# A change to a kernel

A Trainium2 kernel in Tile. Each change is traced through the code before it is run; then its result is given, and at the end why.

## The inputs

From the reference program:

~~~python
D_MODEL = 1024
BATCH = 1
SEQ = 1024
DEPTH = 1
DEC_BATCH = 8
DEC_SEQ = 1
PAST_LEN = 1024
PAGE_SIZE = 128
N_HEADS_A = 8
N_KV_A = 2
HEAD_DIM_A = 64
GROUP_A = N_HEADS_A // N_KV_A
IDX_HEADS = 8
IDX_DIM = 64
TOPK_MAX = 256
Q_BLOCK = 128
ROPE_THETA = 500000.0
H_B = 4
DK_B = 128
DV_B = 128
CONV_K = 4
CHUNK = 64
CONV_DIM = 2 * H_B * DK_B + H_B * DV_B
BRANCH_WIDTH = N_HEADS_A * HEAD_DIM_A
D_FF = -(-8 * D_MODEL // (3 * 256)) * 256
NORM_EPS = 1e-6
NEG_INF = -1e30
IN_SIZES = (N_HEADS_A * HEAD_DIM_A, N_KV_A * HEAD_DIM_A, N_KV_A * HEAD_DIM_A,
            IDX_HEADS * IDX_DIM, IDX_DIM, IDX_HEADS,
            CONV_DIM, H_B, H_B, H_B * DV_B, 2 * D_MODEL)
D_IN = sum(IN_SIZES)
kernel_name = 'hybrid_dsa_gated_delta_gated_merge_step'
_drawn_inputs = setup_inputs
def setup_inputs(seed: int = 0) -> dict:
    key = jax.random.key(seed)
    ks = jax.random.split(key, 24)
    n_pages = PAST_LEN // PAGE_SIZE
    n_used = DEC_BATCH * n_pages
    n_pool = n_used + (n_used + 3) // 4
    def nrm(k, shape, scale=1.0):
        return scale * jax.random.normal(k, shape, jnp.float32)
    page_table = jax.random.permutation(ks[0], n_pool)[:n_used].reshape(DEC_BATCH, n_pages).astype(jnp.int32)
    dt = jnp.exp(jax.random.uniform(ks[1], (DEPTH, H_B), jnp.float32, math.log(1e-3), math.log(1e-1)))
    return {
        'x_prompt': nrm(ks[2], (BATCH, SEQ, D_MODEL)),
        'x_sample': nrm(ks[3], (DEC_BATCH, DEC_SEQ, D_MODEL)),
        'cache_k': nrm(ks[4], (DEPTH, n_pool, PAGE_SIZE, N_KV_A, HEAD_DIM_A)),
        'cache_v': nrm(ks[5], (DEPTH, n_pool, PAGE_SIZE, N_KV_A, HEAD_DIM_A)),
        'cache_idx_k': nrm(ks[6], (DEPTH, n_pool, PAGE_SIZE, IDX_DIM)),
        'state_conv': nrm(ks[7], (DEPTH, DEC_BATCH, CONV_K - 1, CONV_DIM)),
        'state_delta': nrm(ks[8], (DEPTH, DEC_BATCH, H_B, DK_B, DV_B), DK_B ** -0.5),
        'page_table': page_table,
        'norm_mix': 1.0 + nrm(ks[9], (DEPTH, D_MODEL), 0.02),
        'w_in': nrm(ks[10], (DEPTH, D_MODEL, D_IN), D_MODEL ** -0.5),
        'q_norm': 1.0 + nrm(ks[11], (DEPTH, HEAD_DIM_A), 0.02),
        'k_norm': 1.0 + nrm(ks[12], (DEPTH, HEAD_DIM_A), 0.02),
        'w_conv': nrm(ks[13], (DEPTH, CONV_K, CONV_DIM), CONV_K ** -0.5),
        'a_log': jnp.log(jax.random.uniform(ks[14], (DEPTH, H_B), jnp.float32, 1.0, 16.0)),
        'dt_bias': dt + jnp.log(-jnp.expm1(-dt)),
        'delta_norm': 1.0 + nrm(ks[15], (DEPTH, DV_B), 0.02),
        'w_branch': nrm(ks[16], (DEPTH, 2, BRANCH_WIDTH, D_MODEL), BRANCH_WIDTH ** -0.5),
        'w_out': nrm(ks[17], (DEPTH, D_MODEL, D_MODEL), D_MODEL ** -0.5),
        'norm_ffn': 1.0 + nrm(ks[18], (DEPTH, D_MODEL), 0.02),
        'w_gate_up': nrm(ks[19], (DEPTH, D_MODEL, 2 * D_FF), D_MODEL ** -0.5),
        'w_down': nrm(ks[20], (DEPTH, D_FF, D_MODEL), D_FF ** -0.5),
    }
def setup_inputs(seed=0):
    import zlib
    import numpy as np
    out = dict(_drawn_inputs(seed))
    spreads = {}
    factors = {'q_norm': 8.0, 'k_norm': 3.111, 'delta_norm': 8.0, 'norm_ffn': 4.067}
    for name, (base, spread) in spreads.items():
        noise = np.random.default_rng([zlib.crc32(name.encode()), seed]).standard_normal(out[name].shape)
        drawn = base * np.exp(spread * noise) if base else spread * noise
        out[name] = __import__('jax').numpy.asarray(drawn.astype(out[name].dtype))
    for name, factor in factors.items():
        out[name] = (out[name] * factor).astype(out[name].dtype)
    return out
~~~

## The kernel

This version passes the check below. Parts that the changes do not touch are left out, as marked.

~~~python
from contextlib import ExitStack
from itertools import islice
import numpy as np
import concourse.bass as bass
import concourse.tile as tile
from concourse import mybir
F32 = mybir.dt.float32
F32R = mybir.dt.float32r
BF = mybir.dt.bfloat16
F16 = mybir.dt.float16
I32 = mybir.dt.int32
AF = mybir.ActivationFunctionType
# ... lines 13 to 16 left out
T = 1032
NT = 9
NCH = 3
CW = 344
# ... lines 21 to 39 left out
class K:
# ... lines 41 to 48 left out
    def run(self, stages=99):
# ... lines 50 to 52 left out
        self.dp, end_d = self.pool("dram", space=DRAM)
# ... lines 54 to 61 left out
        self.wk, end_wk = self.pool("w1")
# ... lines 63 to 69 left out
        self.wk, end_wk = self.pool("w2b")
# ... lines 71 to 144 left out
    def split(self, hi, lo, src):
        self.nc.scalar.activation(hi, src, AF.Copy)
# ... lines 147 to 159 left out
    def consts(self):
        nc, cp, I = self.nc, self.cp, self.I
        self.ident = self.pp.tile([128, 128], F32, name="ident")
        nc.gpsimd.memset(self.ident, 1.0)
        nc.gpsimd.affine_select(self.ident, self.ident, pattern=[[-1, 128]], compare_op=ALU.is_equal, fill=0.0,
# ... lines 165 to 201 left out
    def dup_T(self, nat, n, heads, psum):
# ... lines 203 to 205 left out
        for h in range(heads):
            nc.tensor.transpose(psum[:, h, :n], d[:n, h].rearrange("p a b -> p (a b)"), self.ident[:n, :n])
    def stack_q(self, dst, nat, n, p):
        nc = self.nc
        m = nat.shape[1] // 2
        for j in range(m):
            nc.tensor.transpose(p[:, j, :n], nat[:, 2 * j:2 * j + 2, :].rearrange("p a b -> p (a b)"), self.ident[:n, :n])
        for e, (a, b) in enumerate(((0, 64), (64, 0))):
            nc.scalar.activation(dst[a:a + 64, e::2, :], p[a:a + 64, :m, :n], AF.Copy)
            nc.vector.tensor_tensor(dst[b:b + 64, e::2, :], p[a:a + 64, :m, :n], dst[a:a + 64, e::2, :].bitcast(F32),
                                    op=ALU.subtract)
    def p0_p1(self):
        nc, I, O, wk = self.nc, self.I, self.O, self.wk
# ... lines 219 to 230 left out
        def weights(hl, c0, c1):
            nonlocal raws
            hi, lo = hl
            for k in range(0, 8, 2):
# ... lines 235 to 242 left out
                nc.scalar.activation(h, raw, AF.Copy)
# ... lines 244 to 280 left out
        nc, I, wk = self.nc, self.I, self.wk
# ... lines 282 to 287 left out
        return x
    xs = {}
    def p0(self, i):
        nc, I, wk = self.nc, self.I, self.wk
        r0, n = rows_of(i)
        x = self.xs.pop(i, None)
        if x is None:
            x = self.x_load(i)
        junk = self.fp.tile([128, T], F32, name="st", tag="st", bufs=1).bitcast(BF)[:, 0:1024]
        ss = wk.tile([128, 1], F32, name="ss", bufs=2)
        nc.scalar.activation(junk[:n], x[:n], AF.Square, accum_out=ss[:n])
        nc.vector.tensor_scalar(ss[:n], ss[:n], 1.0 / 1024, EPS, op0=ALU.mult, op1=ALU.add)
        rs = wk.tile([128, 1], F32, name="rs", bufs=2)
        self.rsqrt(rs[:n], ss[:n])
        nc.vector.scalar_tensor_tensor(x[:n], x[:n], rs[:n], self.gmix[:n], op0=ALU.mult, op1=ALU.mult)
        for half in range(2):
            p = self.ptr()
            for j in range(4):
                k = half * 4 + j
                nc.tensor.transpose(p[:, j, :n], x[:n, k * 128:(k + 1) * 128], self.ident[:n, :n])
            ks = slice(half * 4, half * 4 + 4)
            self.split(self.xhi[:, ks, r0:r0 + n], self.xlo[:, ks, r0:r0 + n], p[:, :, :n])
    def idx_proj(self, i, wA, wB):
        nc, wk, O = self.nc, self.wk, self.O
        r0, n = rows_of(i)
        nat = wk.tile([128, 592], F32, name="nat", tag="nat", bufs=2)
        for (wh, wl), c0 in ((wA, 0), (wB, 296)):
            if i < 2 and c0 == 0:
                continue
            p = self.pproj()
            self.mm3(p[:n, :296], [(self.xhi[:, k, r0:r0 + n], self.xlo[:, k, r0:r0 + n], wh[:, k], wl[:, k])
                                   for k in range(8)])
            nc.scalar.activation(nat[:n, c0:c0 + 296], p[:n, :296], AF.Copy)
        nc.vector.tensor_copy(self.ab[:n, i, :], nat[:n, 576:592])
        h0 = 8 if i < 2 else 0
        X = nat[:n, h0 * 64:576].rearrange("p (h d) -> p h d", d=64)
        self.rope(X, n, i, 1, 9 - h0)
        if i == 8:
            nc.sync.dma_start(O['ik_s'][0, :, 0, :], nat[:n, 512:576])
            nc.vector.tensor_copy(self.iqs, nat[:8, 0:576])
            return
        nc.sync.dma_start(O['ik_p'][0, 0, r0:r0 + n, :], nat[:n, 512:576])
        p = self.ptq()
        self.dup_T(nat[:n, None, 512:576], n, 1, p)
        self.split(self.ik2[:, 0, r0:r0 + n], self.ik2[:, 1, r0:r0 + n], p[:, 0, :])
        if i >= 2:
            self.iq2 = wk.tile([128, 8, 128], F32R, name="iq2", tag="iq2", bufs=2)
            self.stack_q(self.iq2, nat[:n, 0:512].rearrange("p (h d) -> p h d", d=64), n, self.ptq())
    def scores(self, i):
        nc, wk = self.nc, self.wk
        nk = 128 * (i + 1)
        ch = [(0, nk)] if nk <= 512 else [(0, nk // 2), (nk // 2, nk)]
        for c0, c1 in ch:
            Sv = self.S[:, self.soff[i] + c0:self.soff[i] + c1]
            for h in range(8):
                p = self.pacc()[:, :c1 - c0]
                lhs = self.iq2[:, h, :]
                nc.tensor.matmul(p, lhs, self.ik2[:, 0, c0:c1], start=True, stop=False)
                nc.tensor.matmul(p, lhs, self.ik2[:, 1, c0:c1], start=False, stop=True)
                r = self.relu[:, 512 * self.relu_n:512 * self.relu_n + c1 - c0]
                self.relu_n = 1 - self.relu_n
                nc.scalar.activation(r, p, AF.Relu, scale=0.125 * 8 ** -0.5)
                w = self.ab[:, i, h:h + 1]
                if h == 0:
                    nc.vector.tensor_scalar(Sv, r, w, 0.0, op0=ALU.mult, op1=ALU.add)
                else:
                    nc.vector.scalar_tensor_tensor(Sv, r, w, Sv, op0=ALU.mult, op1=ALU.add)
        d = self.S[:, self.soff[i] + 128 * i:self.soff[i] + nk]
        nc.gpsimd.affine_select(d, d, pattern=[[-1, 128]], compare_op=ALU.is_ge, fill=NEG, base=0,
                                channel_multiplier=1)
    def dram(self):
        dp = self.dp
        self.d_g = dp.tile([16, 128, T], F32, name="d_g")
        self.d_z = dp.tile([4, 128, T], F32, name="d_z")
        self.d_qT = dp.tile([4, 128, 1024], F32, name="d_qT")
        self.d_kT = dp.tile([4, 128, 1024], F32, name="d_kT")
        self.d_kn = dp.tile([1024, 512], F32, name="d_kn")
        self.d_vn = dp.tile([1024, 512], F32, name="d_vn")
        self.d_qk = dp.tile([128, 8, 4, 128], F32, name="d_qk")
        self.d_D = dp.tile([128, 8, 4, 128], F32, name="d_D")
# ... lines 368 to 373 stand in the diff
        self.d_v = dp.tile([T, 128], F32, name="d_v")
        self.d_s = dp.tile([8, 6, 128], F32, name="d_s")
        self.d_y = dp.tile([8, 128, T], F32, name="d_y")
        self.d_ob = dp.tile([4, 128, T], F32, name="d_ob")
        self.d_x2 = dp.tile([8, 128, T], F32, name="d_x2")
        self.d_act = dp.tile([22, 128, T], F32, name="d_act")
        self.d_oa = dp.tile([8, 64, 1024], F32, name="d_oa")
    def act_out(self, func, dst, m, w_col, pool, tag, bufs):
        nc = self.nc
        st = pool.tile([128, T], F32, name=tag, tag=tag, bufs=bufs)
        self.proj_T(self.wcols(self.I['w_in'][0], w_col), (self.xhi, self.xlo),
                    lambda p, t0, t1: nc.scalar.activation(st[:, t0:t1], p, func))
        nc.sync.dma_start(dst[m], st)
    def w2(self):
        self.gates = iter(range(15, -1, -1))
        self.msk = self.bp.tile([128, 36 * 128], BF, name="msk")
        self.mskS = self.bp.tile([8, 1025], BF, name="mskS", bufs=1)
        self.scratch = self.sp.tile([128, 2048], F32, name="kvb", tag="kvb", bufs=1)
        self.moff = {i: 128 * (i * (i + 1) // 2) for i in range(8)}
        for h in range(4):
            cq = self.u_tile(h)
            ck = self.u_tile(4 + h)
            self.dl_local(h, cq, ck)
            self.gate(next(self.gates))
            if h == 0:
                self.sample_scores()
        self.block_inverse()
        for h in range(4):
            self.u_tile(8 + h)
        self.conv_out()
    def delta_gates(self):
        nc, cp, I = self.nc, self.cp, self.I
        def sm(name, shape=(128, 9, 4)):
            return cp.tile(list(shape), F32, name=name)
        dtb, al = sm("dtb", (128, 4)), sm("al", (128, 4))
        self.bcast_row(dtb, I['dt_bias'], 4)
        self.bcast_row(al, I['a_log'], 4)
        nc.scalar.activation(al, al, AF.Exp)
        x, e, z, w, s = (sm(f"g{j}") for j in range(5))
        bc = lambda t: t[:, None, :].to_broadcast([128, 9, 4])
        a, b = self.ab[:, :, 8:12], self.ab[:, :, 12:16]
        nc.vector.tensor_tensor(x, a, bc(dtb), op=ALU.add)
        nc.scalar.activation(e, x, AF.Abs)
        nc.scalar.activation(e, e, AF.Exp, scale=-1.0)
        nc.vector.tensor_scalar(z, e, 2.0, None, op0=ALU.add)
        nc.vector.reciprocal(z, z)
        nc.vector.tensor_tensor(z, z, e, op=ALU.mult)
        nc.vector.tensor_tensor(w, z, z, op=ALU.mult)
        nc.vector.tensor_scalar(s, w, 1.0 / 15, None, op0=ALU.mult)
        for d in (13, 11, 9, 7, 5, 3):
            nc.vector.scalar_tensor_tensor(s, s, 1.0 / d, w, op0=ALU.add, op1=ALU.mult)
        nc.vector.scalar_tensor_tensor(s, s, 1.0, z, op0=ALU.add, op1=ALU.mult)
        nc.vector.tensor_scalar(x, x, 0.0, None, op0=ALU.max)
        nc.vector.scalar_tensor_tensor(s, s, 2.0, x, op0=ALU.mult, op1=ALU.add)
        self.g = sm("g")
        nc.vector.scalar_tensor_tensor(self.g, s, -1.0, bc(al), op0=ALU.mult, op1=ALU.mult)
        self.beta = sm("beta")
        nc.scalar.activation(self.beta, b, AF.Exp, scale=-1.0)
        nc.vector.tensor_scalar(self.beta, self.beta, 1.0, None, op0=ALU.add)
        nc.vector.reciprocal(self.beta, self.beta)
        tri = cp.tile([128, 128], F32, name="tri")
        nc.gpsimd.memset(tri, 1.0)
        nc.gpsimd.affine_select(tri, tri, pattern=[[1, 128]], compare_op=ALU.is_ge, fill=0.0, base=0,
                                channel_multiplier=-1)
        ones = self.pp.tile([128, 128], F32, name="ones")
        nc.gpsimd.memset(ones, 1.0)
        self.ones = ones
        g8 = self.g[:, 0:8, :].rearrange("p n h -> p (n h)")
        p = self.ptr().rearrange("p a b -> p (a b)")
        nc.tensor.matmul(p[:, 0:32], tri, g8, start=True, stop=True)
        nc.tensor.matmul(p[:, 32:64], ones, g8, start=True, stop=True)
        self.G = sm("G", (128, 32))
        Gl = sm("Gl", (128, 32))
        nc.vector.tensor_copy(self.G, p[:, 0:32])
        nc.vector.tensor_copy(Gl, p[:, 32:64])
        self.kdec, self.eGl, self.eG = sm("kdec", (128, 32)), sm("eGl", (128, 32)), sm("eG", (128, 32))
        nc.vector.tensor_tensor(self.kdec, Gl, self.G, op=ALU.subtract)
        nc.scalar.activation(self.kdec, self.kdec, AF.Exp)
        nc.scalar.activation(self.eGl, Gl, AF.Exp)
        nc.scalar.activation(self.eG, self.G, AF.Exp)
# ... lines 454 to 456 left out
    def decays(self):
        nc = self.nc
        p = self.ptr()
        nc.tensor.transpose(p[:32, 0, :], self.G, self.ident)
        GT = self.wk.tile([128, 592], F32, name="nat", tag="nat", bufs=2)[:32, 0:128]
        nc.scalar.activation(GT, p[:32, 0, :], AF.Copy)
        nc.sync.dma_start(self.d_G, GT)
        G = self.G.rearrange("p (n h) -> p n h", h=4)
        for h in range(4):
            D = self.wk.tile([128, 1024], F32, name="x", tag="x", bufs=2).rearrange("p (n c) -> p n c", n=8)
# ... lines 467 to 473 left out
    def conv_consts(self):
        nc, cp, wk, I = self.nc, self.cp, self.wk, self.I
# ... lines 476 to 478 left out
        for q in range(3):
# ... lines 480 to 483 left out
            for j in range(4):
                m = 4 * q + j
                nc.tensor.transpose(p[:, 28 * m:28 * m + 28], wc[:, 128 * j:128 * j + 128], self.ident[:28, :28])
# ... lines 487 to 490 left out
    def u_tile(self, m):
        nc, wk, I = self.nc, self.wk, self.I
# ... lines 493 to 496 left out
        def evac(p, t0, t1):
            nc.scalar.activation(us[:, 3 + t0:3 + t1], p, AF.Copy)
        self.proj_T(self.wcols(I['w_in'][0], 1352 + 128 * m), (self.xhi, self.xlo), evac)
        nc.vector.tensor_copy(self.ulast[:, :, m], us[:, 3 + 1021:3 + T])
        nc.scalar.activation(c, us[:, 3:1027], AF.Copy, scale=wt(3))
# ... lines 502 to 509 left out
        for half in range(2):
            p = self.ptr()
            for j in range(4):
                n = half * 4 + j
                nc.tensor.transpose(p[:, j, :], c[:, 128 * n:128 * n + 128], self.ident)
            hs = slice(4 * half, 4 * half + 4)
            if kind < 2:
                sq = self.sm.tile([128, 4, 128], F32, name="sq", tag="sq", bufs=2)
                nc.scalar.activation(sq, p, AF.Square)
                nc.vector.tensor_reduce(self.ssq[:, kind, hs], sq, axis=AX.X, op=ALU.add)
            if kind > 0:
                nc.scalar.activation(cn[:, hs], p, AF.Copy)
        if kind > 0:
            dst = (self.d_kn, self.d_vn)[kind - 1].rearrange("(n p) c -> p n c", p=128)
            nc.sync.dma_start(dst[:, :, 128 * h:128 * h + 128], cn)
        return c
    def dl_local(self, h, cq, ck):
        nc, wk, cp = self.nc, self.wk, self.cp
        Bt = wk.tile([128, T], F32, name="st", tag="st", bufs=3)[:, 0:1024].rearrange("p (n d) -> p n d", d=128)
        qk = self.sm.tile([128, 2, 4, 128], F32, name="qk", tag="qk", bufs=1)
        D, pk = [], []
        for half in range(2):
            D.append(self.sm.tile([128, 4, 128], F32, name="D", tag="D", bufs=2))
            nc.sync.dma_start(D[half], self.d_D[:, 4 * half:4 * half + 4, h, :])
            pq = self.ptx()
            pk.append(self.ptx())
            for j in range(4):
                n = half * 4 + j
                kc = ck[:, 128 * n:128 * n + 128]
                nc.tensor.matmul(pq[:, j, :], kc, cq[:, 128 * n:128 * n + 128], start=True, stop=True)
                nc.tensor.matmul(pk[half][:, j, :], kc, kc, start=True, stop=True)
            nc.vector.tensor_tensor(qk[:, half], pq, D[half], op=ALU.mult)
        nc.sync.dma_start(self.d_qk[:, :, h, :], qk.rearrange("p e n c -> p (e n) c"))
        v = self.ssq.rearrange("p a n -> p (a n)")
        nc.vector.tensor_scalar(v, v, EPS, None, op0=ALU.add)
        r = cp.tile([128, 2, 8], F32, name="rqk", tag="rqk", bufs=2)
        self.rsqrt(r.rearrange("p a n -> p (a n)"), v)
        rk = r[:, 1]
        al, ri = self.alpha[:, :, h], self.rinv[:, :, h]
        nc.vector.tensor_tensor(ri, rk, self.ssq[:, 1], op=ALU.mult)
        nc.vector.tensor_tensor(al, rk, rk, op=ALU.mult)
        nc.vector.tensor_tensor(al, al, self.beta[:, 0:8, h], op=ALU.mult)
        nc.vector.tensor_scalar(self.rq[:, :, h], r[:, 0], 128 ** -0.5, None, op0=ALU.mult)
        nc.vector.tensor_tensor(self.egrq[:, :, h], self.rq[:, :, h],
                                self.eG.rearrange("p (n h) -> p n h", h=4)[:, :, h], op=ALU.mult)
        for n in range(8):
            nc.vector.scalar_tensor_tensor(Bt[:, n, :], pk[n // 4][:, n % 4, :], self.alpha[:, n, h:h + 1], D[n // 4][:, n % 4, :],
                                           op0=ALU.mult, op1=ALU.mult)
        for b in range(4):
            s = slice(32 * b, 32 * b + 32)
            nc.sync.dma_start(self.d_b[b, :, h].rearrange("n i c -> i n c"), Bt[s, :, s])
        nc.sync.dma_start(self.d_Bt[:, :, h, :], Bt)
    def conv_out(self):
        nc, wk, O = self.nc, self.wk, self.O
        t = self.tkp.tile([128, 12, 8], F32, name="cst", bufs=1)
        w = lambda j: self.wcT[:, :, j:j + 1].to_broadcast([128, 12, 8])
        st = self.wcT[:, :, 4:28].rearrange("p m (b j) -> p j m b", j=3)
        nc.vector.tensor_tensor(self.cS, self.ulast[:, 3:11, :].rearrange("p t m -> p m t"), w(3), op=ALU.mult)
        for j in range(3):
            nc.vector.tensor_tensor(t, st[:, j], w(j), op=ALU.mult)
            nc.vector.tensor_tensor(self.cS, self.cS, t, op=ALU.add)
        nc.scalar.activation(self.cS, self.cS, AF.Silu)
        p = self.ptr()
        nc.tensor.transpose(p[:36, 0, :], self.ulast[:, 0:3, :].rearrange("p a b -> p (a b)"), self.ident)
        nc.tensor.transpose(p[:96, 1, :], self.ulast[:, 3:11, :].rearrange("p a b -> p (a b)"), self.ident)
        t = self.sm.tile([128, 4, 128], F32, name="nq", tag="nq", bufs=2)[:96, 0:2]
        nc.vector.tensor_copy(t[:36, 0], p[:36, 0])
        nc.vector.tensor_copy(t[:, 1], p[:96, 1])
        nc.sync.dma_start(O['conv_p'][0, 0].rearrange("j (m c) -> (j m) c", c=128), t[:36, 0])
        for b in range(8):
            nc.sync.dma_start(O['conv_s'][0, b, 2].rearrange("(m c) -> m c", c=128), t[12 * b:12 * b + 12, 1])
    def block_inverse(self):
        nc, wk = self.nc, self.wk
        B = wk.tile([128, T], F32, name="c", tag="c", bufs=4)[:, 0:1024].rearrange("p (i c) -> p i c", c=32)
        U = wk.tile([128, T], F32, name="c", tag="c", bufs=4)[:, 0:1024].rearrange("p (i c) -> p i c", c=32)
        nc.sync.dma_start(B.rearrange("p i c -> p (i c)"), self.d_b.rearrange("b n h i c -> (b n h) (i c)"))
        nc.gpsimd.memset(U, 1.0)
        nc.gpsimd.affine_select(U, U, pattern=[[-1, 32], [1, 32]], compare_op=ALU.is_equal, fill=0.0, base=0,
                                channel_multiplier=0)
        t = self.scratch[:, 1600:1856]
        for j in range(31, 0, -1):
            w = 32 - j
            tv = t[:, :j * w].rearrange("p (a b) -> p a b", a=j)
            nc.vector.tensor_tensor(tv, B[:, 0:j, j:j + 1].to_broadcast([128, j, w]),
# ... lines 594 to 599 stand in the diff
            self.gq = self.cp.tile([128, 2, 64], F32, name="gqk")
            self.bcast_row(self.gq[:, 0], I['q_norm'], 64)
            self.bcast_row(self.gq[:, 1], I['k_norm'], 64)
        t_sb = self.fp.tile([128, T], F32, name="st", tag="st", bufs=1)
        self.proj_T(self.wcols(I['w_in'][0], 128 * m), (self.xhi, self.xlo),
                    lambda p, t0, t1: nc.scalar.activation(t_sb[:, t0:t1], p, AF.Copy))
        nat = wk.tile([128, 8, 128], F32, name="nq", tag="nq", bufs=1)
        for half in range(2):
            p = self.ptq()
            for j in range(4):
                n = 4 * half + j
                nc.tensor.transpose(p[:, j, :], t_sb[:, 128 * n:128 * n + 128], self.ident)
            nc.scalar.activation(nat[:, 4 * half:4 * half + 4], p, AF.Copy)
        p = self.ptq()
        nc.tensor.transpose(p[:8, 0, :], t_sb[:, 1024:T], self.ident)
        ns = self.fp.tile([128, CW], F32, name="gs", tag="gs", bufs=3)[:8, 0:128]
        nc.scalar.activation(ns, p[:8, 0, :], AF.Copy)
        nc.sync.dma_start(self.d_s[:, m], ns)
        def rows(d):
            return d[0:1024].rearrange("(i p) c -> p i c", p=128)
        if m < 5:
            nv = nat.rearrange("p i (h d) -> p (i h) d", d=64)
            self.head_norm(nv, 128, [(slice(0, 16), m // 4)], "ss8")
            self.rope(nv, 128, 0, 8, 2)
        if m < 4:
            nc.sync.dma_start(rows(self.d_q)[:, :, 128 * m:128 * m + 128], nat)
        else:
            nc.sync.dma_start(rows((self.d_k, self.d_v)[m - 4]), nat)
            nc.sync.dma_start(rows(O[('k_p', 'v_p')[m - 4]][0, 0].rearrange("t g d -> t (g d)")), nat)
        if m == 3:
            natS = wk.tile([128, 8, 128], F32, name="nq", tag="nq", bufs=1)[:8]
            nc.sync.dma_start(natS[:, 0:6], self.d_s)
            nv = natS[:, 0:5].rearrange("p i (h d) -> p (i h) d", d=64)
            self.head_norm(nv, 8, [(slice(0, 8), 0), (slice(8, 10), 1)], "ss8")
            self.rope(nv, 8, 8, 1, 10)
            nc.sync.dma_start(self.d_q[1024:T], natS[:, 0:4])
            for a, d in (('k_s', self.d_k), ('v_s', self.d_v)):
                src = natS[:, 4 if a == 'k_s' else 5]
                nc.sync.dma_start(d[1024:T], src)
                nc.sync.dma_start(O[a][0, :, 0].rearrange("t g d -> t (g d)"), src)
    def head_norm(self, nv, n, gains, tag):
        nc, g = self.nc, nv.shape[1]
        ss = self.cp.tile([128, 2, 16], F32, name=tag, tag=tag, bufs=2)
        for a in range(0, g, 8):
            b = min(a + 8, g)
            sq = self.wk.tile([128, 8, 64], F32, name="sq", tag="sq", bufs=1)[:n, :b - a]
            nc.scalar.activation(sq, nv[:, a:b], AF.Square)
            nc.vector.tensor_reduce(ss[:n, 0, a:b], sq, axis=AX.X, op=ALU.add)
        nc.vector.tensor_scalar(ss[:n, 0, :g], ss[:n, 0, :g], 1.0 / 64, EPS, op0=ALU.mult, op1=ALU.add)
        self.rsqrt(ss[:n, 1, :g], ss[:n, 0, :g], "rstq")
        nc.vector.tensor_tensor(nv, nv, ss[:n, 1, :g, None].to_broadcast([n, g, 64]), op=ALU.mult)
        for h, r in gains:
            v = nv[:, h]
            nc.vector.tensor_tensor(v, v, self.gq[:n, r, None, :].to_broadcast([n, v.shape[1], 64]), op=ALU.mult)
    def select(self, views, pool, act=()):
        nc = self.nc
        m = len(views)
        def sm(name, dt=I32):
            return pool.tile([128, 8], dt, name=name, tag=name, bufs=2)[:, :m]
        F, C, M, cnt, lim = sm("thr"), sm("cand"), sm("acc"), sm("cnt", F32), sm("lim", F32)
        sc = self.scratch.bitcast(BF)
        junk, junka = sc[:, 0:1025], sc[:, 1026:2051]
        nc.vector.memset(cnt, 0.0)
        for j, (s, _) in enumerate(views):
            nc.vector.memset(lim[:, j:j + 1], float(s.shape[1] - (512 if j in act else 256)))
        def descend(thr):
            for j, (s, _) in enumerate(views):
                r, n = s.shape
                if j in act:
                    nc.scalar.activation(junka[:r, :n], s, AF.Sign, scale=-1.0, bias=thr[:r, j:j + 1],
                                         accum_out=cnt[:r, j:j + 1])
                else:
                    nc.vector.tensor_scalar(junk[:r, :n], s, thr[:r, j:j + 1], 0.0, op0=ALU.is_lt, op1=ALU.add,
                                            accum_out=cnt[:r, j:j + 1])
            nc.vector.tensor_tensor(M, cnt, lim, op=ALU.is_le)
        nc.vector.memset(C, 0)
        descend(C.bitcast(F32))
        nc.vector.tensor_scalar(F, M, -1.0, None, op0=ALU.add)
        for bit in range(30, -1, -1):
            nc.vector.tensor_scalar(C, F, 1 << bit, None, op0=ALU.bitwise_xor)
# ... lines 680 to 715 left out
    def topk(self):
# ... lines 717 to 724 left out
        for i in range(2, 8):
            nk = 128 * (i + 1)
            views.append((self.S[:, self.soff[i]:self.soff[i] + nk], self.msk[:, self.moff[i]:self.moff[i] + nk]))
        views.append((self.Ss, self.mskS))
        self.select(views, self.tkp, (4, 5, 6))
    def scan(self):
# ... lines 731 to 733 left out
        self.up, end_u = self.pool("blocks")
        self.wk, end_dl = self.pool("delta")
# ... lines 736 to 739 left out
        self.wk, self.rp = self.qp, True
# ... lines 741 to 813 left out
        self.wk, self.end_sa = self.pool("sample", side="right")
# ... lines 815 to 833 left out
    def load_oa(self, tiles, pool, c0, c1):
        raws = [self.stage[:, T + CW * j:T + CW * j + CW] for j in range(2)]
        raws.append(pool.tile([128, CW], F32, name="raw", tag="raw", bufs=1))
# ... lines 837 to 860 left out
    def pd(self, tag="pd"):
        return self.ps.tile([128, 4, 128], F32, name=tag, tag=tag, bufs=1 if tag == "po" else 2)
    def load_kv(self):
        nc, sp, tk = self.nc, self.sp, self.tkp
        self.k2 = sp.tile([128, 4224], F32R, name="k2", tag="S", bufs=1)[:, 0:4096].rearrange("p (g e t) -> p g e t", g=2, e=2)
        self.v2 = sp.tile([128, 2048], F32R, name="v2", tag="kvb", bufs=1).rearrange("p (j g d) -> p j g d", j=8, g=2)
        for j in range(0, 8, 2):
            kn = tk.tile([128, 4, 128], F32, name="kvn", tag="kvn", bufs=1).rearrange("p (a g) d -> p a g d", g=2)
            r = slice(128 * j, 128 * j + 256)
            src = self.d_k[r].rearrange("(a p) (g d) -> p a g d", p=128, g=2)
            for e in range(2):
                for a in range(2):
                    nc.sync.dma_start(kn[:, a, :, 64 * e:64 * e + 64], src[:, a])
            p = self.ptq()
            for a in range(2):
                for g in range(2):
                    nc.tensor.transpose(p[:, 2 * g + a, :], kn[:, a, g], self.ident)
            self.split(self.k2[:, :, 0, r], self.k2[:, :, 1, r], p.rearrange("p (g a) t -> p g (a t)", a=2))
        for j in range(0, 8, 4):
            vn = tk.tile([128, 4, 128], F32, name="kvn", tag="kvn", bufs=1)
            nc.sync.dma_start(vn, self.d_v[128 * j:128 * j + 512].rearrange("(a p) c -> p a c", p=128))
            vn = vn.rearrange("p a (g d) -> p a g d", d=64)
            self.split(self.v2[:, j:j + 4, :, 0:64], self.v2[:, j:j + 4, :, 64:128], vn)
    def att_scores(self, i, g, P):
        nc, ap = self.nc, self.ap
        t0, nk = 128 * i, 128 * (i + 1)
        if g == 0:
            self.qn = ap.tile([128, 512], F32, name="qn", tag="qn", bufs=1)
            nc.sync.dma_start(self.qn, self.d_q[t0:t0 + 128])
        q2 = ap.tile([128, 4, 128], F32R, name="q2", tag="q2", bufs=2)
        self.stack_q(q2, self.qn[:, 256 * g:256 * g + 256].rearrange("p (h d) -> p h d", d=64), 128, self.pT())
        ch = [(0, nk)] if nk <= 512 else [(0, nk // 2), (nk // 2, nk)]
        m0 = self.moff[i]
        st = ap.tile([128, 2, 2, 4], F32, name="st", tag="st", bufs=3)
        ng, sm = st[:, 0], st[:, 1, 0]
        def score(j):
            P[j] = ap.tile([128, T], F32, name="P", tag="P", bufs=8)
            for c, (a, b) in enumerate(ch):
                p = self.pL()[:, :b - a]
                nc.tensor.matmul(p, q2[:, j, :], self.k2[:, g, 0, a:b], start=True, stop=False)
                nc.tensor.matmul(p, q2[:, j, :], self.k2[:, g, 1, a:b], start=False, stop=True)
                nc.vector.tensor_tensor_reduce(P[j][:, a:b], p, self.msk[:, m0 + a:m0 + b], -0.125,
                                               3e38 if c == 0 else ng[:, 0, j:j + 1], ALU.add, ALU.min,
                                               ng[:, c, j:j + 1])
        def exp(j):
            nc.scalar.activation(P[j][:, :nk], P[j][:, :nk], AF.Exp, scale=-1.0, bias=ng[:, len(ch) - 1, j:j + 1],
                                 accum_out=sm[:, j:j + 1])
        def norm(j):
            if j in RECIP:
                v = sm[:, j:j + RECIP[j]]
                nc.vector.reciprocal(v, v)
            if j in NORM_ACT:
                nc.scalar.activation(P[j][:, :nk], P[j][:, :nk], AF.Copy, scale=sm[:, j:j + 1])
            else:
                nc.vector.tensor_scalar(P[j][:, :nk], P[j][:, :nk], sm[:, j:j + 1], None, op0=ALU.mult)
        for f, j in ORDER:
            (score, exp, norm)[f](j)
            yield
    def att_out(self, i, g, P):
        nc, ap = self.nc, self.ap
        t0 = 128 * i
        if g == 0:
            self.oT = ap.tile([128, 4, 128], F32, name="oT", tag="oT", bufs=1)
        pv = self.pv()
        for s in range(i + 1):
            p = self.pT()
            for j in range(4):
                nc.tensor.transpose(p[:, j, :], P[j][:, 128 * s:128 * s + 128], self.ident)
            ph = ap.tile([128, 512], F32R, name="ph", tag="ph", bufs=2)
            pl = ap.tile([128, 512], F32R, name="pl", tag="pl", bufs=2)
            self.split(ph, pl, p.rearrange("p a b -> p (a b)"))
            nc.tensor.matmul(pv, self.v2[:, s, g, :], ph, start=(s == 0), stop=False)
            nc.tensor.matmul(pv, self.v2[:, s, g, :], pl, start=False, stop=(s == i))
            yield
        a, b = (0, 64) if g == 0 else (64, 0)
        tmp = ap.tile([128, 4, 128], F32, name="pvt", tag="pvt", bufs=1)
        pv4 = pv.rearrange("p (a b) -> p a b", a=4)
        nc.scalar.activation(tmp[a:a + 64], pv4[b:b + 64], AF.Copy)
        nc.vector.tensor_tensor(self.oT[a:a + 64], pv4[a:a + 64], tmp[a:a + 64], op=ALU.add)
        nc.sync.dma_start(self.d_oa[4 * g:4 * g + 4, :, t0:t0 + 128].rearrange("j d t -> d j t"), self.oT[a:a + 64])
    def dl_setup(self):
        nc, wk, cp = self.nc, self.wk, self.cp
        self.dn = cp.tile([128, 1], F32, name="dn")
        nc.sync.dma_start(self.dn, self.I['delta_norm'].rearrange("a c -> c a"))
        self.Ub, self.Bo = [], []
        for j in range(2):
            u = self.up.tile([128, 4, 128], F32, name=f"Ub{j}", bufs=1)
            b = self.up.tile([128, 4, 128], F32, name=f"Bo{j}", bufs=1)
            nc.gpsimd.memset(u, 0.0)
# ... lines 950 to 972 stand in the diff
        P1 = wk.tile([128, 4, 128], F32, name="P1", tag="P1", bufs=1)
        nc.scalar.activation(P1, p, AF.Copy)
        p = self.pd("pi")
        for h in range(4):
            nc.tensor.matmul(p[:, h], P1[:, h], Ub[:, h], start=True, stop=True)
        U = wk.tile([128, 4, 128], F32, name="U1", tag="U1", bufs=2)
        nc.vector.tensor_tensor(U, Ub, p, op=ALU.subtract)
        p = self.pd("pi")
        for h in range(4):
            nc.tensor.transpose(p[:64, h, 0:64], U[0:64, h, 0:64], self.ident[:64, :64])
        T1 = wk.tile([64, 4, 64], F32, name="T1", tag="T1", bufs=1)
        nc.scalar.activation(T1, p[:64, :, 0:64], AF.Copy)
        p = self.pd("pi")
        for h in range(4):
            nc.tensor.matmul(p[:64, h, 0:64], Bt[:, h, :], T1[:, h], start=True, stop=True)
        P2 = wk.tile([128, 4, 64], F32, name="P2", tag="P2", bufs=1)
        nc.vector.tensor_copy(P2[64:128], p[:64, :, 0:64])
        p = self.pd("pi")
        for h in range(4):
            nc.tensor.matmul(p[:64, h, 0:64], P2[64:128, h], U[64:128, h, 64:128], start=True, stop=True)
        nc.scalar.activation(U[0:64, :, 64:128], p[:64, :, 0:64], AF.Copy, scale=-1.0)
        return U
    def dl_chunk(self, n):
        nc, wk = self.nc, self.wk
        r = slice(128 * n, 128 * n + 128)
        def load(name, src):
            t = wk.tile([128, 4, 128], F32, name=name, tag=name, bufs=1 if name in ("qk", "zs") else 2)
            nc.sync.dma_start(t, src)
            return t
        kT = load("kT", self.d_kT[:, :, r].rearrange("h p t -> p h t"))
        qT = load("qT", self.d_qT[:, :, r].rearrange("h p t -> p h t"))
        kn = load("kn", self.d_kn[r].rearrange("p (h d) -> p h d", h=4))
        vn = load("vn", self.d_vn[r].rearrange("p (h d) -> p h d", h=4))
        qk = load("qk", self.d_qk[:, n])
        zs = load("zs", self.d_z[:, :, r].rearrange("h p t -> p h t"))
        U = self.dl_inverse(n)
        St = self.St
        col = lambda t, h: t[:, 4 * n + h:4 * n + h + 1]
        c3 = lambda t, h: t[:, n, h:h + 1]
        for h in range(4):
            nc.scalar.activation(kn[:, h], kn[:, h], AF.Copy, scale=col(self.kdec, h))
            nc.scalar.activation(vn[:, h], vn[:, h], AF.Copy, scale=c3(self.rinv, h))
        X = vn
        if n:
            p = self.pd()
            for h in range(4):
                nc.tensor.matmul(p[:, h], kT[:, h], St[:, h], start=True, stop=True)
            for h in range(4):
                nc.vector.scalar_tensor_tensor(X[:, h], p[:, h], col(self.neg_eG, h), vn[:, h], op0=ALU.mult, op1=ALU.add)
        p = self.pd()
        for h in range(4):
            nc.tensor.matmul(p[:, h], U[:, h], X[:, h], start=True, stop=True)
        V = wk.tile([128, 4, 128], F32, name="V", tag="V", bufs=1)
        nc.vector.tensor_tensor(V, p, self.alpha[:, n, :, None].to_broadcast([128, 4, 128]), op=ALU.mult)
        p = self.pd()
        for h in range(4):
            nc.tensor.matmul(p[:, h], kn[:, h], V[:, h], start=True, stop=True)
        Sn = wk.tile([128, 4, 128], F32, name="S", tag="S", bufs=2)
        if n:
            for h in range(4):
                nc.vector.scalar_tensor_tensor(Sn[:, h], St[:, h], col(self.eGl, h), p[:, h], op0=ALU.mult, op1=ALU.add)
        else:
            nc.vector.tensor_copy(Sn, p)
        o = wk.tile([128, 4, 128], F32, name="o", tag="o", bufs=1)
        if n:
            p = self.pd()
            for h in range(4):
                nc.tensor.matmul(p[:, h], qT[:, h], St[:, h], start=True, stop=True)
            for h in range(4):
                nc.scalar.activation(o[:, h], p[:, h], AF.Copy, scale=c3(self.egrq, h))
        p = self.pd()
        for h in range(4):
            nc.tensor.matmul(p[:, h], qk[:, h], V[:, h], start=True, stop=True)
        for h in range(4):
            if n:
                nc.vector.scalar_tensor_tensor(o[:, h], p[:, h], c3(self.rq, h), o[:, h], op0=ALU.mult, op1=ALU.add)
            else:
                nc.vector.tensor_scalar(o[:, h], p[:, h], c3(self.rq, h), None, op0=ALU.mult)
        self.St = Sn
        self.o_norm(o, zs, slice(128 * n, 128 * n + 128), 128)
    def o_norm(self, o, zs, cols, n):
# ... lines 1054 to 1060 left out
        p = self.pd("po")
        nc.vector.tensor_tensor(o[:n], o[:n], ss[:n, 1, :, None].to_broadcast([n, 4, 128]), op=ALU.mult)
        for h in range(4):
            nc.tensor.transpose(p[:, h, :n], o[:n, h], self.ident[:n, :n])
# ... lines 1065 to 1067 left out
    def sample_consts(self):
# ... lines 1069 to 1079 left out
        for p in range(4):
            ix = self.pp.tile([128, 1], I32, name=f"pidx{p}")
            nc.vector.scalar_tensor_tensor(ix, pt[:, p:p + 1], 8.0, subf, op0=ALU.mult, op1=ALU.add)
            self.pidx.append(ix)
        eye8 = self.ident[0:8, 0:8]
# ... lines 1085 to 1109 left out
    def sample_scores(self):
        nc, wk, I = self.nc, self.wk, self.I
# ... lines 1112 to 1115 left out
        for q in range(2):
            dup = self.sm.tile([128, 4, 128], F32, name="sq", tag="sq", bufs=2).rearrange("p a (b c) -> p a b c", b=2)[:8]
            nc.vector.tensor_copy(dup, iq[:, 4 * q:4 * q + 4, None, :].to_broadcast([8, 4, 2, 64]))
            for j in range(4):
                h = 4 * q + j
                nc.tensor.transpose(p[:, 8 * h:8 * h + 8], dup[:, j].rearrange("p a b -> p (a b)"), self.ident[:8, :8])
# ... lines 1122 to 1129 left out
        for q in range(4):
# ... lines 1131 to 1133 left out
            for half in range(2):
                p = self.ptr()
                for j in range(4):
                    r = 2 * (4 * half + j)
                    nc.tensor.transpose(p[:, j, :], ig[:, r:r + 2, :].rearrange("p a b -> p (a b)"), self.ident)
                nc.scalar.activation(ikT[:, 4 * half:4 * half + 4, :], p, AF.Copy)
# ... lines 1140 to 1144 left out
        for par in range(2):
# ... lines 1146 to 1148 left out
            nc.scalar.activation(dst, p[:8].rearrange("b (rp row) -> b rp row", rp=8), AF.Copy)
# ... lines 1150 to 1156 left out
    def sample_attend(self, mg):
        nc, wk, I = self.nc, self.wk, self.I
# ... lines 1159 to 1167 left out
        for j in range(4):
            nc.tensor.transpose(p[:, 8 * j:8 * j + 8], qp[:, j].rearrange("p a b -> p (a b)"), self.ident[:8, :8])
        nc.tensor.transpose(p[:, 32:40], ks, self.ident[:8, :8])
# ... lines 1171 to 1189 left out
        for q in range(4):
            kg = wk.tile([128, 16, 128], F32, name="kvg", tag="kvg", bufs=3)
            self.gather(kg.rearrange("p r d -> p (r d)"), I['cache_k'], q)
            for half in range(2):
                kT = wk.tile([128, 8, 128], F32, name="kTp", tag="kTp", bufs=1)
                for c in range(2):
                    yield
                    p = self.ptq()
                    for j in range(4):
                        nc.tensor.transpose(p[:, j, :], kg[:, 8 * half + 4 * c + j, :], self.ident)
                    nc.scalar.activation(kT[:, 4 * c:4 * c + 4, :], p, AF.Copy)
# ... lines 1201 to 1227 left out
        for half in range(2):
            yield
            p = self.ptq().rearrange("p a b -> p (a b)")
            for j in range(8):
                nc.tensor.transpose(p[:64, 64 * j:64 * j + 64], P[:, 8 * half + j, :], self.ident[:64, :64])
# ... lines 1233 to 1238 left out
        nc.tensor.transpose(p[:8, 0:64], Pn.to_broadcast([64, 8]), self.ident[:64, :64])
# ... lines 1240 to 1253 left out
        for q in range(4):
            nc.tensor.transpose(o[:, 16 * q:16 * q + 16], oS[:, q], self.ident[:16, :16])
        ov = o[:, 0:64].rearrange("p (b h) -> p h b", h=8)
        for h in range(8):
            hi, lo = (t[64 * (h % 2):64 * (h % 2) + 64, 1024:T] for t in self.oa[h // 2])
            src = ov[64 * (h // 4):64 * (h // 4) + 64, h]
            nc.scalar.activation(hi, src, AF.Copy)
            nc.vector.tensor_tensor(lo, src, hi.bitcast(F32), op=ALU.subtract)
    def sample_delta(self):
        nc, wk, I, O, cp = self.nc, self.sd, self.I, self.O, self.cp
# ... lines 1264 to 1291 left out
        tt(gd, self.ident[:8, None, 0:8].to_broadcast([8, 8, 8]),
# ... lines 1293 to 1331 left out
        nc.tensor.transpose(p[:32, 128:256], kr, self.ident)
        nc.tensor.transpose(p[:32, 256:384], kS, self.ident)
# ... lines 1334 to 1340 left out
        for h in range(4):
            for half in range(2):
# ... lines 1343 to 1345 left out
                tt(um, kv[:, 1:2, :].to_broadcast([32, 4, 128]),
                   self.ident[:32, c:c + 4, None].to_broadcast([32, 4, 128]), op=ALU.mult)
# ... lines 1348 to 1354 left out
    def x_T(self, half):
        nc, I = self.nc, self.I
        for i in range(NT):
# ... lines 1358 to 1362 left out
            for j in range(4):
                nc.tensor.transpose(p[:, j, :n], x[:n, 128 * j:128 * j + 128], self.ident[:n, :n])
            nc.scalar.activation(self.x2h[half][:, :, r0:r0 + n], p[:, :, :n], AF.Copy)
    def w45(self):
# ... lines 1367 to 1370 left out
        wk, end_wk = self.pool("stage")
        rs = self.stage[:, 0:T]
        self.x2h.append(xp.tile([128, 4, T], F32, name="x21", bufs=1))
# ... lines 1374 to 1445 left out
    def prepare(self, s, pool, H, gf, x2, b12=None):
# ... lines 1447 to 1456 left out
        for c in range(2):
            p = self.pproj()
            for j in range(3):
                i = 3 * c + j
                nc.tensor.transpose(p[:, n * j:n * j + n], r[:, i:i + 1].to_broadcast([n, 128]), self.ident[:n, :n])
            nc.scalar.activation(sqa[:, QT * c:QT * c + QT], p[:, 0:QT], AF.Copy)
# ... lines 1463 to 1509 left out
    def gate_up(self, f, halves, H, ex, ops=None):
# ... lines 1511 to 1531 left out
        U = {}
# ... lines 1533 to 1536 left out
        def product(src, x, t, first):
            a = operand(src)
            made.append(a)
# ... lines 1540 to 1548 left out
        def part(tag, p=None):
            t = ex.tile([128, QT], F32, name=tag, tag=tag, bufs=2)
            if p is not None:
                nc.scalar.activation(t, p, AF.Copy)
            return t
        product(lambda: A12, "B21", "B", True)
        product(lambda: A11, "B11", "A", True)
        for s in halves:
            add(0, s, 0, part("E", ps["A", s]), ps["B", s])
# ... lines 1558 to 1560 left out
        for s in halves:
            U[s] = part("U", ps["A", s])
            e = part("E")
            nc.vector.tensor_tensor(e, U[s], ps["D", s], op=ALU.add)
            add(1, s, 1, e, ps["F", s])
        if one:
            ps["D", s], U2 = bank("B"), e
        product(lambda: mix(S[3], A12, S[2]), "B22", "D", one)
        for s in halves:
            add(0, s, 1, U2 if one else U[s], ps["D", s])
        product(lambda: A22, "T4", "F", False)
        for s in halves:
            t = slice(HALF * s, HALF * s + HALF)
            add(1, s, 0, U[s], ps["F", s])
# ... lines 1575 to 1590 left out
        wk, end_wk = self.pool("yo")
# ... lines 1592 to 1611 left out
    def store_y(self, m, x2, wk):
        nc, O = self.nc, self.O
        cs = slice(128 * m, 128 * m + 128)
        for q in range(3):
            i0, ni, n = 4 * q, (4, 4, 1)[q], (128, 128, 8)[q]
            p = self.ptr()
            for j in range(ni):
                r0 = 128 * (i0 + j)
                nc.tensor.transpose(p[:n, j, :], x2(m)[:, r0:r0 + n], self.ident)
            y = wk.tile([128, ni, 128], F32, name="yo", tag=f"yo{ni}", bufs=2)
            nc.scalar.activation(y[:n, :ni], p[:n, :ni], AF.Copy)
# ... lines 1623 to 1656 left out
~~~

## The check

Each version is built for the chip and then run in the instruction-level simulator with its race detector on. The run must end, and the outputs must be finite and agree with the reference within bounds. A version can fail by a data race, a semaphore race, a deadlock, NaN or inf, wrong values, a read of memory that it has not written, or a refusal by the build. The simulator fills memory that was never written with NaN and refuses most reads of bytes that still belong to an earlier tile. Tile gives a tile its slot at its first write; tiles of one tag take their slots in the order in which the code first writes them, while other ready work may be reordered; a deadlock over slots is found when the kernel is built. The race detector takes semaphore waits and drains, with what follows from them, as order. Queue order serves between TensorE's matmuls and transposes, except in the row-tile case below; on another engine it does not order a compute instruction's write after an earlier compute instruction's read, whatever the distance. It also counts as data races, when nothing orders them, two engines on one PSUM bank and 32-partition quadrant, reads included; two matmuls from different row tiles of one tiling mode into one bank and quadrant; and two Pool instructions in which different Q7 cores both read or both write the same 16 partitions, the cores being counted from each operand's start partition. A wait on an engine's compute instruction covers its earlier compute instructions. Most reads of SBUF or PSUM bytes last written under another tensor's name are refused, padding included.

## Change 1, to the kernel above

~~~diff
--- before.py
+++ after.py
@@ -368,6 +368,7 @@
         self.d_G = dp.tile([32, 128], F32, name="d_G")
         self.d_Bt = dp.tile([128, 8, 4, 128], F32, name="d_Bt")
         self.d_b = dp.tile([4, 8, 4, 32, 32], F32, name="d_b")
+        self.d_ut = dp.tile([4, 8, 4, 32, 32], F32, name="d_ut")
         self.d_u = dp.tile([4, 8, 4, 32, 32], F32, name="d_u")
         self.d_q = dp.tile([T, 512], F32, name="d_q")
         self.d_k = dp.tile([T, 128], F32, name="d_k")
@@ -594,6 +595,8 @@
                                     U[:, j:j + 1, j:32].to_broadcast([128, j, w]), op=ALU.mult)
             nc.vector.tensor_tensor(U[:, 0:j, j:32], U[:, 0:j, j:32], tv, op=ALU.subtract)
         nc.sync.dma_start(self.d_u.rearrange("b n h i c -> (b n h) (i c)"), U.rearrange("p i c -> p (i c)"))
+        nc.scalar.activation(B, U.rearrange("p i c -> p c i"), AF.Copy)
+        nc.sync.dma_start(self.d_ut.rearrange("b n h i c -> (b n h) (i c)"), B.rearrange("p i c -> p (i c)"))
     def qkv(self, m):
         nc, wk, I, O = self.nc, self.wk, self.I, self.O
         if m == 4:
@@ -950,23 +953,21 @@
             nc.gpsimd.memset(b, 0.0)
             self.Ub.append(u)
             self.Bo.append(b)
+        self.T0 = self.up.tile([128, 4, 128], F32, name="T0", bufs=1)
+        nc.gpsimd.memset(self.T0, 0.0)
         self.St = None
     def dl_inverse(self, n):
         nc, wk = self.nc, self.wk
-        Ub, Bo = self.Ub[n % 2], self.Bo[n % 2]
+        Ub, Bo, T0 = self.Ub[n % 2], self.Bo[n % 2], self.T0
         for b in range(4):
             s = slice(32 * b, 32 * b + 32)
+            nc.sync.dma_start(T0[s, :, s], self.d_ut[b, n].rearrange("h i c -> i h c"))
             nc.sync.dma_start(Ub[s, :, s], self.d_u[b, n].rearrange("h i c -> i h c"))
         for b in (0, 2):
             s, d = slice(32 * b, 32 * b + 32), slice(32 * b + 32, 32 * b + 64)
             nc.sync.dma_start(Bo[s, :, d], self.d_Bt[s, n, :, d])
         Bt = wk.tile([64, 4, 64], F32, name="Btl", tag="Btl", bufs=1)
         nc.sync.dma_start(Bt, self.d_Bt[0:64, n, :, 64:128])
-        p = self.pd("pi")
-        for h in range(4):
-            nc.tensor.transpose(p[:, h], Ub[:, h], self.ident)
-        T0 = wk.tile([128, 4, 128], F32, name="T0", tag="T0", bufs=1)
-        nc.scalar.activation(T0, p, AF.Copy)
         p = self.pd("pi")
         for h in range(4):
             nc.tensor.matmul(p[:, h], Bo[:, h], T0[:, h], start=True, stop=True)
~~~

### Trace

1. The hunks in order.
 - Hunk 1: `dram()` gains `self.d_ut`, shape [4, 8, 4, 32, 32] F32, a DRAM tile under its own name, between `d_b` and `d_u`.
 - Hunk 2: the end of `block_inverse` gains a ScalarE Copy from a permuted view of `U` into `B` (tag "c", bufs=4), and a sync DMA from `B` to `d_ut`.
 - Hunk 3a: `dl_setup` gains `self.T0`, [128, 4, 128] F32, in pool `up`, bufs=1, with a Pool memset to 0.
 - Hunk 3b: `dl_inverse` takes `T0` from `self.T0` and gains four DMAs from `d_ut[b, n]` into its diagonal blocks.
 - Hunk 3c: one `pd("pi")` PSUM tile, four PE transposes, the `wk` tile "T0" and its ScalarE evacuation are removed.

2. Index check of the transposed copy. `U` is [128, 32, 32] viewed as p, i, c. `U.rearrange("p i c -> p c i")` gives an input whose element [p, a, b] is U[p, b, a]; its free steps are 1 over a and 32 over b. The output `B` has element [p, a, b] at 32a + b. So B[p, a, b] = U[p, b, a]. With a=0, b=31: B[p, 0, 31] = U[p, 31, 0], which is 0 in an upper triangular block. With a=31, b=0: B[p, 31, 0] = U[p, 0, 31], the top right corner. That is the per-block transpose. The shapes agree at [128, 32, 32], and dim 0 steps one row on both sides, as the Trainium skill's SBUF page requires of an engine operand. Both are F32 in SBUF, which ScalarE may read and write. There is no overlap within one tile: `B` and `U` are two tiles of tag "c".

3. Is all of `U` written when the copy reads it? `nc.gpsimd.memset(U, 1.0)` covers all 1024 columns of the view, the `affine_select` turns every 32x32 block into an identity, and the loop j=31..1 subtracts `tv` from U[:, 0:j, j:32]. At j=31 one element changes per partition; at j=16, 16x16=256; at j=1, 31. The last VectorE subtract writes U[:, 0:1, 1:32]. The copy reads the whole of `U` after it, so it gets a read-after-write wait on VectorE; a wait on one compute instruction of an engine covers its earlier compute instructions.

4. Does the write to `B` destroy anything still needed? `B` is loaded by `nc.sync.dma_start(B...` from `d_b`, and its readers are the VectorE multiplies with `B[:, 0:j, j:j + 1]`, the last at j=1. That multiply precedes the last subtract on VectorE, and step 3's wait lies behind both. The load into `B` itself was awaited by the first multiply at j=31. So write-after-read and write-after-write both have a semaphore path. No later printed line reads the old `B`. The copy and the DMA `U` -> `d_u` only read `U` together, which is no conflict. The order of `B` against its outgoing DMA is a ScalarE-to-sync dependency on the same tile, tracked by Tile.

5. Slots of tag "c". Assuming `u_tile` allocates its `c` from this tag (those lines are left out), the loop h=0..3 makes eight tiles through `u_tile` (0 to 7), `B` and `U` come after them, then `u_tile(8)` to `u_tile(11)`. With four slots, `B` and `U` hold two while they are in use, and a later tile, such as that of `u_tile(10)`, can take the slot of `B` once it is released. That release now also waits for the copy and the DMA to `d_ut`. Can this close a cycle? The copy waits for the VectorE chain, the chain waits for the load from `d_b` and for the `memset` and `affine_select` on `U`, and `d_b` is written in `dl_local` for h=0..3, all earlier. Neither the copy nor the DMA waits for anything from `u_tile(10)`. The slot is released later, never withheld.

6. The DRAM round trip. The write is `self.d_ut.rearrange("b n h i c -> (b n h) (i c)")`: 4*8*4 = 128 rows of 1024, partition p = 32b + 4n + h. `B` holds the same row order, since it was loaded with the same rearrangement of `d_b`. The read `self.d_ut[b, n].rearrange("h i c -> i h c")` is [32, 4, 32] and the destination `T0[s, :, s]` is [32, 4, 32]. For b=0, n=0 it reads rows 0..3; for b=2, n=3 rows 76..79; for b=3, n=7 rows 124..127. Every byte read was written by the one DMA in `block_inverse`, under the name `d_ut`. The write comes from `w2`; the read follows it in the scan, and a tile of `dp` carries its dependency, so the read waits for the write's completion semaphore. This matters because the skill's DMA page says two DMAs on one queue are not ordered by it.

7. Does the new `T0` equal the removed one? The old tile was the transpose of the whole 128x128 `Ub[:, h]`, whose off-diagonal blocks are zero from the memset and whose diagonal blocks are U. The transpose has the transposed blocks on the diagonal at the same places and zeros elsewhere. The new tile has memset zeros outside and `d_ut` blocks, U transposed by step 2, inside. The DMAs touch only T0[32b:32b+32, :, 32b:32b+32], so the zeros persist across all eight chunks. The F32 copy passes values unchanged, Copy with no scale. Values agree.

8. First fill of `T0`. The Pool memset writes the whole tile in `dl_setup`, starting at partition 0 like its neighbours on `u` and `b`, and on different tiles. The n=0 DMAs write into blocks after it, a Pool-to-DMA write-after-write on a tracked tile. The matmul `nc.tensor.matmul(p[:, h], Bo[:, h], T0[:, h]...)` reads all 128 columns; it depends on the memset for the zeros and on the four DMAs for the blocks. Nothing read is unwritten.

9. Reuse of `T0` with one buffer: can chunk n+1's DMA overwrite it under chunk n's matmuls? At n=0 four matmuls h=0..3 read it. At n=1, `nc.sync.dma_start(T0[s, :, s], ...)` writes the same bytes through the same tile, so Tile gives it a wait on those PE reads. The same holds from n=3 to n=4 and from 6 to 7. The DMA-to-DMA overwrite is ordered through the matmul, which waited for the earlier DMA. Unlike `Ub`, this costs prefetch only.

10. Could the wait stall the sync queue in a cycle? The n+1 DMA waits for chunk n's four matmuls, which need `Bo` and `T0` of chunk n; both are DMAs earlier in code. Those matmuls also need a "pi" PSUM tile, freed by evacuations from chunk n-1 that need no DMA of chunk n+1. No back edge appears.

11. Removed block. "pi" has two buffers; the printed part of the function used five after the removed one (P1, U, T1, P2, final). Each is written by PE and evacuated by ScalarE or VectorE before its slot rotates, so losing one shifts the parity only. The first product now waits for the `T0` DMAs instead of the ScalarE copy. The old `Ub` transposes were readers of `Ub`; the remaining readers `matmul(..., P1[:, h], Ub[:, h])` and `tensor_tensor(U, Ub, p...)` still wait for the `Ub` DMAs themselves.

12. Space. `T0` is 4*128*4 = 2048 bytes per partition; `blocks` grows by that and `delta` shrinks by it. The two pools are opened on adjacent lines in `scan`, so their sum is unchanged while both live. Their ends are in left-out lines, and the growth is small.

13. Weighing. No fault survived. The riskiest new access is the DMA into the single `T0` for chunk n+1 beside chunk n's matmuls; it is closed because `self.T0` is one pool tile whose PE readers Tile makes the DMA wait for. Second is the ScalarE overwrite of `B`, closed by its dependency on the final VectorE subtract. What is left is the unprinted pool ends. The forecast is a pass.

Verdict before the run: it passes the check (chance of passing: 90 in 100).

### Result

The version passed the check. It also gave the right result on a Trainium2 chip.

## Why change 1 passed

A near version was refused by the build:

~~~text
ValueError: Not enough space for pool "delta" with 39 kb per partition, max_allocated=0 in MemoryType.SB. There was 37.46875 kb per partition left
  Pool allocated at kernel.py:48
  line 1656, in kernel: K(ctx, tc, I, O).run()
  line 86, in run: end_p()
  line 48, in <lambda>: return cm.__enter__(), (lambda: cm.__exit__(None, None, None))
~~~

From that version to this one:

~~~diff
--- before.py
+++ after.py
@@ -946,5 +946,5 @@
         self.dn = cp.tile([128, 1], F32, name="dn")
         nc.sync.dma_start(self.dn, self.I['delta_norm'].rearrange("a c -> c a"))
-        self.Ub, self.Bo, self.T0 = [], [], []
+        self.Ub, self.Bo = [], []
         for j in range(2):
             u = self.up.tile([128, 4, 128], F32, name=f"Ub{j}", bufs=1)
@@ -954,11 +954,10 @@
             self.Ub.append(u)
             self.Bo.append(b)
-            t = self.up.tile([128, 4, 128], F32, name=f"T0{j}", bufs=1)
-            nc.gpsimd.memset(t, 0.0)
-            self.T0.append(t)
+        self.T0 = self.up.tile([128, 4, 128], F32, name="T0", bufs=1)
+        nc.gpsimd.memset(self.T0, 0.0)
         self.St = None
     def dl_inverse(self, n):
         nc, wk = self.nc, self.wk
-        Ub, Bo, T0 = self.Ub[n % 2], self.Bo[n % 2], self.T0[n % 2]
+        Ub, Bo, T0 = self.Ub[n % 2], self.Bo[n % 2], self.T0
         for b in range(4):
             s = slice(32 * b, 32 * b + 32)
~~~

The tightest point was SBUF space. One [128, 4, 128] F32 tile takes 4 × 128 × 4 = 2048 bytes per partition. The change adds one such tile to `self.up` ("blocks") through `name="T0", bufs=1` and removes the `wk` tile "T0" from "delta", so the two pools together stay the same size.

The near version made `f"T0{j}"` for both j, 4 KiB in "blocks". The build then found 37.46875 kb left for a "delta" of 39 kb, short by 1.53125 kb. Dropping one tile returns 2 kb, leaving 39.46875 kb, which fits with 0.46875 kb spare. The rule comes from the message.

With one buffer, the DMA into `T0[s, :, s]` for the next chunk reuses bytes that the matmuls on `T0[:, h]` read. `self.T0` is one pool tile, so Tile makes the DMA wait for those readers. The zeros outside the diagonal blocks stay from `nc.gpsimd.memset(self.T0, 0.0)`, because the DMAs write only the diagonal blocks. The contents match the removed PE transpose: `U.rearrange("p i c -> p c i")` transposes each block, and `d_ut` is written and read in the row order b, n, h.

The trace in hindsight. Step 12 decided the space: 2048 bytes into "blocks", the same out of "delta"; the near run confirms how narrow that was. Steps 9 and 10 decided the reuse of the single buffer.

Step 3 is false in "At j=31 one element changes per partition": `U[:, 0:j, j:32]` is then 31 × 1, so 31 elements change. Its conclusion about the wait on the last subtract is untouched.

Step 5 assumed that `u_tile` takes its `c` from tag "c", which stands in left-out lines; step 12 left the pool ends open. The pass settles that both the slots and the space work out here.

To carry over. When a per-chunk tile moves from a working pool to a persistent pool open at the same time, add what one pool gains and the other loses in bytes, and check that a second copy for overlap still fits. With a single copy, check that each refill waits for the previous chunk's readers.
